# A change to a kernel

A Trainium2 kernel in Tile for eight cores. Each change is traced through the code before it is run; then its result is given, and at the end why.

## The inputs

From the reference program:

~~~python
D_MODEL = 1024
BATCH = 1
SEQ = 512
DEPTH = 1
MIX_WIDTH = D_MODEL
SGU_WIDTH = MIX_WIDTH // 2
SGU_HEADS = 4
SGU_HEAD_DIM = SGU_WIDTH // SGU_HEADS
SGU_CHUNK = 128
RET_WIDTH = MIX_WIDTH - SGU_WIDTH
RET_HEADS = 4
RET_HEAD_DIM = RET_WIDTH // RET_HEADS
RET_CHUNK = 128
ROPE_BASE = 10000.0
IN_WIDTH = 2 * SGU_WIDTH + 4 * RET_WIDTH
IN_SPLITS = (SGU_WIDTH, 2 * SGU_WIDTH, 2 * SGU_WIDTH + RET_WIDTH,
             2 * SGU_WIDTH + 2 * RET_WIDTH, 2 * SGU_WIDTH + 3 * RET_WIDTH)
PEER_HEADS = 8
PEER_N_KEYS = 128
PEER_N_EXPERTS = PEER_N_KEYS * PEER_N_KEYS
PEER_TOPK = 16
PEER_QUERY_DIM = 256
PEER_KEY_DIM = PEER_QUERY_DIM // 2
PEER_TOKEN_BLOCK = 128
LN_EPS = 1e-5
GN_EPS = 1e-5
DEEPNORM_ALPHA = (2.0 * DEPTH) ** 0.25
DEEPNORM_BETA = (8.0 * DEPTH) ** -0.25
kernel_name = "hybrid_sgu_retention_peer_deepnorm"
_drawn_inputs = setup_float32
def setup_float32(seed: int = 0) -> dict:
    key = jax.random.key(0)
    ks = jax.random.split(key, 20)
    f32 = jnp.float32
    nrm = lambda k, shape, scale: jax.random.normal(k, shape, f32) * scale
    base_decay = jnp.asarray(np.log(2.0 ** (5.0 + np.arange(RET_HEADS)) - 1.0), f32)
    return {
        "x": jax.random.normal(ks[0], (BATCH, SEQ, D_MODEL), f32),
        "w_in": nrm(ks[1], (DEPTH, D_MODEL, IN_WIDTH), D_MODEL ** -0.5),
        "sgu_ln_w": 1.0 + nrm(ks[2], (DEPTH, SGU_WIDTH), 0.02),
        "sgu_ln_b": nrm(ks[3], (DEPTH, SGU_WIDTH), 0.02),
        "sgu_w_s": nrm(ks[4], (DEPTH, SGU_HEADS, SGU_CHUNK, SGU_CHUNK), SGU_CHUNK ** -0.5),
        "sgu_b": 1.0 + nrm(ks[5], (DEPTH, SGU_HEADS, SGU_CHUNK), 0.02),
        "ret_decay_fwd": base_decay[None] + nrm(ks[6], (DEPTH, RET_HEADS), 0.05),
        "ret_decay_bwd": base_decay[None] + nrm(ks[7], (DEPTH, RET_HEADS), 0.05),
        "ret_gn_w": 1.0 + nrm(ks[8], (DEPTH, RET_WIDTH), 0.02),
        "w_out": nrm(ks[9], (DEPTH, MIX_WIDTH, D_MODEL), DEEPNORM_BETA * MIX_WIDTH ** -0.5),
        "ln1_w": 1.0 + nrm(ks[10], (DEPTH, D_MODEL), 0.02),
        "ln1_b": nrm(ks[11], (DEPTH, D_MODEL), 0.02),
        "peer_w_q": nrm(ks[12], (DEPTH, D_MODEL, PEER_HEADS * PEER_QUERY_DIM), D_MODEL ** -0.5),
        "peer_sub_keys": nrm(ks[13], (DEPTH, PEER_HEADS, 2, PEER_N_KEYS, PEER_KEY_DIM), PEER_KEY_DIM ** -0.5),
        "peer_u": nrm(ks[14], (DEPTH, PEER_N_EXPERTS, D_MODEL), D_MODEL ** -0.5),
        "peer_v": nrm(ks[15], (DEPTH, PEER_N_EXPERTS, D_MODEL), DEEPNORM_BETA),
        "ln2_w": 1.0 + nrm(ks[16], (DEPTH, D_MODEL), 0.02),
        "ln2_b": nrm(ks[17], (DEPTH, D_MODEL), 0.02),
    }
def setup_float32(seed=0):
    import zlib
    import numpy as np
    out = dict(_drawn_inputs(seed))
    spreads = {}
    factors = {'sgu_ln_w': 3.209,
     'sgu_ln_b': 3.275,
     'sgu_b': 3.139,
     'ret_gn_w': 3.358,
     'ln2_w': 2.855,
     'ln2_b': 2.874}
    for name, (base, spread) in spreads.items():
        noise = np.random.default_rng([zlib.crc32(name.encode()), seed]).standard_normal(out[name].shape)
        drawn = base * np.exp(spread * noise) if base else spread * noise
        out[name] = __import__('jax').numpy.asarray(drawn.astype(out[name].dtype))
    for name, factor in factors.items():
        out[name] = (out[name] * factor).astype(out[name].dtype)
    return out
def setup_inputs():
    return {k: jnp.asarray(v).astype(jnp.bfloat16) for k, v in setup_float32(0).items()}
~~~

## The kernel

This version passes the check below.

~~~python
import math
import numpy as np
import ml_dtypes
from concourse import mybir
import concourse.bass as bass
BF = mybir.dt.bfloat16
FP = mybir.dt.float16
F32 = mybir.dt.float32
I32 = mybir.dt.int32
U16 = mybir.dt.uint16
Alu = mybir.AluOpType
Act = mybir.ActivationFunctionType
AX = mybir.AxisListType
ALPHA = 2.0 ** 0.25
EPS = 1e-5
NWARM = 10
GROUP = [list(range(8))]
RECTS = ((0, 1, 16), (1, 1, 8), (2, 2, 5), (4, 4, 3), (8, 8, 1))
NCAND = sum(n * b for _, n, b in RECTS)
def input_shard_spec():
    all8 = ("core_a", "core_b", "hbm")
    head = ("core_a", "core_b")
    return {
        "sgu_w_s": (None, head, None, None),
        "sgu_b": (None, head, None),
        "sgu_ln_w": (None, head),
        "sgu_ln_b": (None, head),
        "ret_decay_fwd": (None, head),
        "ret_decay_bwd": (None, head),
        "ret_gn_w": (None, head),
        "peer_w_q": (None, None, all8),
        "peer_sub_keys": (None, all8, None, None, None),
        "peer_u": (None, all8, None),
        "peer_v": (None, all8, None),
    }
def _common_table():
    eye = np.eye(128, dtype=np.float32)
    p = np.arange(128)
    fold = 0.5 * ((p[:, None] % 64) == (p[None, :] % 64)).astype(np.float32)
    m = np.arange(32)
    sel = ((p[:, None] % 16) == (m[None, :] % 16)).astype(np.float32)
    hsel = np.zeros((128, 4, 2, 32), np.float32)
    for i in range(4):
        for h in range(2):
            hsel[:, i, h, :] = p[:, None] == (64 * h + 16 * i + m % 16)[None, :]
    fold4 = 0.25 * ((p[:, None] % 32) == (p[None, :] % 32)).astype(np.float32)
    iota2 = np.tile(np.arange(128, dtype=np.int32)[None, :], (128, 2))
    parts = [
        eye.astype(ml_dtypes.bfloat16).view(np.uint16),
        eye.astype(np.float16).view(np.uint16),
        sel.astype(ml_dtypes.bfloat16).view(np.uint16),
        hsel.reshape(128, 256).astype(np.float16).view(np.uint16),
        np.ascontiguousarray(fold).view(np.uint16),
        np.ascontiguousarray(fold4).view(np.uint16),
        np.ascontiguousarray(iota2).view(np.uint16),
    ]
    return np.ascontiguousarray(np.concatenate(parts, 1))
def _parity_table():
    rows = []
    p = np.arange(128)[:, None]
    c = np.arange(384)[None, :]
    inv = 10000.0 ** (-np.arange(64, dtype=np.float32) / 64.0)
    for par in range(2):
        own = np.arange(256) + 256 * par
        oth = np.arange(256) + 256 * (1 - par)
        pos = np.concatenate([own, oth]).astype(np.float32)
        ang = inv[:, None].astype(np.float32) * pos[None, :]
        cos = np.concatenate([np.cos(ang), np.cos(ang)], 0)
        sin = np.concatenate([-np.sin(ang), np.sin(ang)], 0)
        d_own = (c - p - 128).astype(np.float32)
        d_oth = d_own + 256 * (2 * par - 1)
        mask = np.where((np.arange(8) & 1) == par, 0.25, 0.0)[None, :].repeat(128, 0)
        rows.append(np.concatenate([cos, sin, d_own, d_oth, mask], 1).astype(np.float16))
    return np.ascontiguousarray(np.stack(rows).view(np.uint16))
def kernel(tc, ins, outs):
    nc = tc.nc
    out = outs[0]
    x, w_in, w_out = ins["x"], ins["w_in"], ins["w_out"]
    V, S, G, T = nc.vector, nc.scalar, nc.gpsimd, nc.tensor
    ct_dram = nc.inline_tensor(_common_table(), "common_tab")
    pt_dram = nc.inline_tensor(_parity_table(), "parity_tab")
    from contextlib import ExitStack
    with ExitStack() as es:
        es.enter_context(tc.manual_schedule(engines={mybir.EngineType.PE, mybir.EngineType.Activation, mybir.EngineType.DVE, mybir.EngineType.Pool, mybir.EngineType.SP}))
        sb = es.enter_context(tc.sbuf_pool(name="sb", bufs=1))
        sh = es.enter_context(tc.sbuf_pool(name="sh", bufs=4))
        uvp = es.enter_context(tc.sbuf_pool(name="uvp", bufs=8))
        wk = es.enter_context(tc.sbuf_pool(name="wk", bufs=2))
        pmm = es.enter_context(tc.psum_pool(name="pmm", bufs=5))
        ptp = es.enter_context(tc.psum_pool(name="ptp", bufs=2))
        pac = es.enter_context(tc.psum_pool(name="pac", bufs=1))
        def ps(shape, dt=F32, name="mm"):
            return pmm.tile(shape, dt, tag="mm", name=name)
        stR = sb.tile([128, 8, 4], F32, name="stR")
        adst = sb.tile([128, 8, 32], FP, name="adst")
        rdst = sb.tile([128, 8, 32], FP, name="rdst")
        hTc = [sb.tile([128, 8, 256], FP, name=f"hT{c}") for c in range(2)]
        seld = sb.tile([16, 8, 192], FP, name="seld")
        gd = [sb.tile([128, 8, 256], FP, name=f"gd{i}") for i in range(4)]
        rcv = [sb.tile([128, 1024], BF, name=f"rcv{i}") for i in range(4)]
        cc = es.enter_context(tc.collective(
            replica_groups=GROUP, sems=22,
            shared_outs=[t[:] for t in [stR, adst, rdst, *hTc, seld, *gd, *rcv]]))
        sem_i = [0]
        def send(dst, src, **kw):
            s = cc.sems[sem_i[0]]
            sem_i[0] += 1
            inc = cc.remote_dma_broadcast_einops(dst, src, remote_sem=s, **kw)
            cc.wait_inc(s, inc, acquire=[dst])
        pid = nc.sync.partition_id()
        par = pid % 2
        hcol = (pid >> 1).with_bounds(min_val=0, max_val=3) * 128
        ct = sb.tile([128, 1568], U16, name="ct")
        idb = ct[:, 0:128].bitcast(BF)
        idh = ct[:, 128:256].bitcast(FP)
        sel32 = ct[:, 256:288].bitcast(BF)
        hsel = ct[:, 288:544].bitcast(FP).rearrange("p (i h m) -> p i h m", i=4, h=2)
        fold = ct[:, 544:800].bitcast(F32)
        fold4 = ct[:, 800:1056].bitcast(F32)
        ci = ct[:, 1056:1568].bitcast(I32)
        iotx = sb.tile([128, 128, 8], FP, name="iotx")
        x2 = x[0].rearrange("(h a p) d -> h p a d", h=2, p=128)
        nc.scalar.dma_start(out=ct[:], in_=ct_dram[:, :])
        xn = [sh.tile([128, 2, 1024], BF, tag="zx", name=f"xn{h}") for h in range(2)]
        nc.sync.dma_start(out=xn[0][:], in_=x2[bass.ds(par, 1)][0])
        nc.sync.dma_start(out=xn[1][:], in_=x2[bass.ds(1 - par, 1)][0])
        W = [sh.tile([128, 768], BF, tag="uw", bufs=16, name=f"W{d}") for d in range(8)]
        pt = sb.tile([128, 1800], FP, name="pt")
        dec = sb.tile([128, 2], BF, name="dec")
        nc.scalar.dma_start(out=dec[:, 0:1], in_=ins["ret_decay_fwd"][:, :].to_broadcast([128, 1]))
        nc.scalar.dma_start(out=dec[:, 1:2], in_=ins["ret_decay_bwd"][:, :].to_broadcast([128, 1]))
        for d in range(8):
            nc.sync.dma_start(
                out=W[d][:].rearrange("p (s c) -> p s c", s=6),
                in_=w_in[0, d * 128:(d + 1) * 128, :].rearrange("p (s c) -> p s c", s=6)[:, :, bass.ds(hcol, 128)])
            if d == 3:
                nc.sync.dma_start(out=pt[:], in_=pt_dram[bass.ds(par, 1)][0].bitcast(FP))
        cosT, sinT = pt[:, 0:512], pt[:, 512:1024]
        mask8 = pt[:, 1792:1800]
        wsn = sb.tile([128, 128], BF, name="wsn")
        vecs = sb.tile([128, 3, 128], BF, name="vecs")
        bs = sb.tile([128, 1], BF, name="bs")
        skn = sb.tile([128, 2, 128], BF, name="skn")
        for k, n in enumerate(("sgu_ln_w", "sgu_ln_b", "ret_gn_w")):
            nc.sync.dma_start(out=vecs[:, k, :], in_=ins[n][:, :].to_broadcast([128, 128]))
        nc.sync.dma_start(out=wsn[:], in_=ins["sgu_w_s"][0, 0])
        nc.sync.dma_start(out=bs[:], in_=ins["sgu_b"][0].rearrange("h l -> l h"))
        wo = [sh.tile([128, 2, 1024], BF, tag="wg", name=f"wo{c}") for c in range(4)]
        un = [uvp.tile([128, 2, 1024], BF, tag="uv", name=f"u{c}") for c in range(8)]
        def load_wo(c):
            nc.sync.dma_start(out=wo[c][:], in_=w_out[0, c * 256:(c + 1) * 256, :].rearrange("(k p) n -> p k n", p=128))
        uv = ins["peer_u"][0].rearrange("(e p) d -> p e d", p=128)
        vv = ins["peer_v"][0].rearrange("(e p) d -> p e d", p=128)
        def load_u(c):
            nc.sync.dma_start(out=un[c][:], in_=uv[:, c * 2:(c + 1) * 2, :])
        xo = sb.tile([128, 512], BF, name="xo")
        xa = sb.tile([128, 512], FP, name="xa")
        ln1 = sb.tile([128, 2, 512], BF, name="ln1")
        ln2 = sb.tile([128, 2, 256], BF, name="ln2")
        wq = sb.tile([128, 8, 256], BF, name="wq")
        x_r = x[0].rearrange("(p r j) d -> r p j d", p=2, r=8)
        def gate(dst, src):
            V.tensor_copy(dst, src)
        load_wo(0)
        wz = sb.tile([128, 512], BF, name="wz")
        V.memset(wz[:], 0.0)
        lnsc = sb.tile([128, 1], F32, name="lnsc")
        V.memset(lnsc[:], math.log(128.0 ** -0.5))
        mhalf = sb.tile([128, 2], F32, name="mhalf")
        V.memset(mhalf[:], -0.5)
        ceps = sb.tile([128, 2], F32, name="ceps")
        V.memset(ceps[:, 0:1], 0.0)
        V.memset(ceps[:, 1:2], EPS)
        wp = pac.tile([128, 512], F32, name="wp", tag="acc")
        def warm(n):
            for _ in range(n):
                T.matmul(wp[:], wz[:, 0:128], wz[:], start=True, stop=True)
        warm(NWARM)
        G.iota(iotx[:], [[1, 128], [0, 8]], base=0, channel_multiplier=0, allow_small_or_imprecise_dtypes=True)
        S.preload_act_table_set("natural_log_exp_and_others")
        xTt = [sh.tile([128, 4, 512], BF, tag="zx", name=f"xT{g}") for g in range(2)]
        def xTd(d, lo, n):
            return xTt[d // 4][:, d % 4, lo:lo + n]
        for a in range(4):
            for g in range(2):
                p_ = ptp.tile([128, 4, 128], BF, tag="tp", name="xtp")
                for k in range(4):
                    T.transpose(p_[:, k, :], xn[a // 2][:, a % 2, (g * 4 + k) * 128:(g * 4 + k + 1) * 128], idb)
                (V.tensor_copy if g else S.copy)(xTt[g][:, :, a * 128:(a + 1) * 128], p_[:])
            warm(2)
        dx = sb.tile([128, 2], F32, name="dx")
        V.tensor_copy(dx[:], dec[:])
        dneg = sb.tile([128, 2], F32, name="dneg")
        V.scalar_tensor_tensor(dneg[:], dx[:], -1.0, dx[:], Alu.mult, Alu.min)
        de = sb.tile([128, 2], F32, name="de")
        S.activation(de[:], dneg[:], Act.Exp)
        dl = sb.tile([128, 2], F32, name="dl")
        S.activation(dl[:], de[:], Act.Ln, bias=1.0)
        lg = sb.tile([128, 2], F32, name="lg")
        V.scalar_tensor_tensor(lg[:], dx[:], 0.0, dl[:], Alu.min, Alu.subtract)
        nlb = sb.tile([128, 1], F32, name="nlb")
        V.tensor_scalar(nlb[:], lg[:, 1:2], -1.0, None, Alu.mult)
        ex = wk.tile([128, 768], F32, name="ex", tag="sx", bufs=1)
        V.tensor_scalar(ex[:], pt[:, 1024:1792], nlb[:], None, Alu.mult)
        V.scalar_tensor_tensor(ex[:], pt[:, 1024:1792], lg[:, 0:1], ex[:], Alu.mult, Alu.min)
        Dm = sb.tile([128, 2, 384], FP, name="Dm")
        S.activation(Dm[:].rearrange("p a c -> p (a c)"), ex[:], Act.Exp, bias=lnsc[:])
        S.preload_act_table_set("gelu_and_others")
        gnw = sb.tile([128, 128], FP, name="gnw")
        rs = sb.tile([128, 2], F32, name="rs")
        t2 = sb.tile([128, 128], FP, name="t2")
        wsT = sb.tile([128, 128], BF, name="wsT")
        skT = sb.tile([128, 256], BF, name="skT")
        def w_view(d, sl):
            return W[d][:].rearrange("p (a b) -> p a b", a=3)[:, sl, :]
        nat = [ps([128, 512], name=f"nat{t}") for t in range(2)]
        kT_ps = ps([128, 512], name="kT")
        qT_ps = ps([128, 256], name="qT")
        vo_ps = ps([128, 2, 128], name="vo")
        for d in range(8):
            fl = dict(start=d == 0, stop=d == 7)
            for t in range(2):
                T.matmul(nat[t][:], xTd(d, t * 128, 128), w_view(d, slice(0, 3, 2)), **fl)
            T.matmul(kT_ps[:], W[d][:, 384:512], xTd(d, 0, 512), **fl)
            T.matmul(qT_ps[:], W[d][:, 256:384], xTd(d, 0, 256), **fl)
        for t in range(2):
            for d in range(8):
                T.matmul(vo_ps[:, t, :], xTd(d, (2 + t) * 128, 128), W[d][:, 512:640], start=d == 0, stop=d == 7)
        p_ = ptp.tile([128, 128], BF, tag="tp", name="wstp")
        T.transpose(p_[:], wsn[:], idb)
        guv = sb.tile([128, 2, 256], FP, name="guv")
        rv = sb.tile([128, 4, 128], FP, name="rv")
        th = sb.tile([128, 2, 128], FP, name="th")
        rgc = sb.tile([128, 2, 128], FP, name="rgc")
        sg = sb.tile([128, 2, 128], FP, name="sg")
        kr = sb.tile([128, 512], FP, name="kr")
        qr = sb.tile([128, 256], FP, name="qr")
        ksw = sb.tile([128, 512], FP, name="ksw")
        qsw = sb.tile([128, 256], FP, name="qsw")
        mv = sb.tile([128, 2, 2], F32, name="mv")
        st = sb.tile([128, 2, 2], F32, name="st")
        b6s = [wk.tile([128, 6], F32, name="b6") for t in range(2)]
        for t in range(2):
            S.activation(guv[:, t, :], nat[t][:, 0:256], Act.Gelu)
            V.bn_stats(b6s[t][:], guv[:, t, 128:256])
        S.copy(ksw[0:64, :], kT_ps[64:128, :])
        S.copy(ksw[64:128, :], kT_ps[0:64, :])
        S.copy(qsw[0:64, :], qT_ps[64:128, :])
        S.copy(qsw[64:128, :], qT_ps[0:64, :])
        for t in range(2):
            S.copy(rv[:, t, :], nat[t][:, 256:384])
        S.copy(rv[:, 2:4, :], vo_ps[:])
        S.copy(wsT[:], p_[:])
        for t in range(2):
            S.activation(th[:, t, :], nat[t][:, 384:512], Act.Tanh, scale=0.5)
            S.copy(rgc[:, t, :], nat[t][:, 384:512])
        for t in range(2):
            V.bn_aggr(mv[:, t, :], b6s[t][:])
        V.tensor_tensor(st[:, :, 1], mv[:, :, 0], mv[:, :, 0], Alu.mult)
        V.tensor_copy(st[:, :, 0], mv[:, :, 0])
        V.scalar_tensor_tensor(st[:, :, 1], st[:, :, 1], EPS, mv[:, :, 1], Alu.add, Alu.add)
        send(stR[:], st[:].rearrange("p a b -> p (a b)"), repeat="R p f -> S p R f")
        warm(4)
        for src, dst, sw, n in ((kT_ps, kr, ksw, 512), (qT_ps, qr, qsw, 256)):
            V.tensor_tensor(dst[:], src[:], cosT[:, 0:n], Alu.mult)
            V.tensor_tensor(sw[:], sw[:], sinT[:, 0:n], Alu.mult)
            V.tensor_tensor(dst[:], dst[:], sw[:], Alu.add)
        s_ps = []
        for m in range(4):
            p_ = ps([128, 256], name="rs_ps")
            T.matmul(p_[:], kr[:, m * 128:(m + 1) * 128], qr[:], start=True, stop=True)
            s_ps.append(p_)
        warm(4)
        for c in (1, 2, 3):
            gate(wo[c][0:1, 0, 0:1], stR[0:1, 0, 0:1])
            load_wo(c)
        for h in range(2):
            nc.sync.dma_start(out=xo[h * 64:(h + 1) * 64, :], in_=x_r[bass.ds(pid, 1)][0, :, :, h * 512:(h + 1) * 512])
        for k, n in enumerate(("ln1_w", "ln1_b")):
            for h in range(2):
                nc.sync.dma_start(out=ln1[h * 64:(h + 1) * 64, k, :], in_=ins[n][:, h * 512:(h + 1) * 512].to_broadcast([64, 512]))
        nc.sync.dma_start(out=skn[:], in_=ins["peer_sub_keys"][0, 0].rearrange("t n k -> n t k"))
        load_u(0)
        stm = sb.tile([128, 8, 4], F32, name="stm")
        V.tensor_tensor(stm[:], stR[:], mask8.unsqueeze(2).to_broadcast([128, 8, 4]), Alu.mult)
        sts = sb.tile([128, 2, 2], F32, name="sts")
        V.tensor_reduce(sts[:].rearrange("p a b -> p (a b)"), stm[:].rearrange("p r f -> p f r"), AX.X, Alu.add)
        svar = sb.tile([128, 2], F32, name="svar")
        V.tensor_tensor(svar[:], sts[:, :, 0], sts[:, :, 0], Alu.mult)
        V.tensor_tensor(svar[:], sts[:, :, 1], svar[:], Alu.subtract)
        def rstd(name, var, n):
            r = sb.tile([128, n], F32, name=name)
            G.tensor_tensor(r[:], var, mhalf[:, 0:n], Alu.pow)
            return r
        gw = sb.tile([128, 2, 128], FP, name="gw")
        gc = sb.tile([128, 2, 128], FP, name="gc")
        bc2 = lambda ap: ap.unsqueeze(1).to_broadcast([128, 2, 128])
        G.tensor_tensor(gw[:], guv[:, :, 0:128], bc2(vecs[:, 0, :]), Alu.mult)
        srs = rstd("srs", svar[:], 2)
        V.tensor_scalar(gnw[:], vecs[:, 2, :], 0.5, None, Alu.mult)
        sd = sb.tile([128, 4, 256], FP, name="sd")
        for m in range(4):
            lo = 128 - 128 * (m % 2)
            V.tensor_tensor(sd[:, m, :], s_ps[m][:], Dm[:, m // 2, lo:lo + 256], Alu.mult)
        xh = sb.tile([128, 2, 128], FP, name="xh")
        for t in range(2):
            V.tensor_scalar(xh[:, t, :], guv[:, t, 128:256], sts[:, t, 0:1], srs[:, t:t + 1], Alu.subtract, Alu.mult)
        V.tensor_reduce(rs[:, 0:1], wsn[:], AX.X, Alu.add)
        V.tensor_copy(rs[:, 1:2], bs[:])
        V.tensor_scalar(t2[:], vecs[:, 1, :], rs[:, 0:1], rs[:, 1:2], Alu.mult, Alu.add)
        G.tensor_tensor(sg[:], th[:], rgc[:], Alu.mult)
        G.tensor_tensor(sg[:], sg[:], rgc[:], Alu.add)
        G.tensor_tensor(sg[:], sg[:], bc2(gnw[:]), Alu.mult)
        G.tensor_tensor(gc[:], guv[:, :, 0:128], bc2(t2[:]), Alu.mult)
        o_ps = ps([128, 2, 128], name="o_ps")
        for t in range(2):
            for m in range(4):
                T.matmul(o_ps[:, t, :], sd[:, m, t * 128:(t + 1) * 128], rv[:, m, :], start=m == 0, stop=m == 3)
        pm = ps([128, 256], name="pm")
        T.matmul(pm[:], wsT[:], xh[:].rearrange("p t c -> p (t c)"), start=True, stop=True)
        warm(6)
        mvr = sb.tile([128, 2, 2], F32, name="mvr")
        b6s = [wk.tile([128, 6], F32, name="b6r") for t in range(2)]
        for t in range(2):
            V.bn_stats(b6s[t][:], o_ps[:, t, :])
        for t in range(2):
            V.bn_aggr(mvr[:, t, :], b6s[t][:])
        rv2 = sb.tile([128, 2], F32, name="rv2")
        V.tensor_scalar(rv2[:], mvr[:, :, 1], EPS, None, Alu.add)
        rr = rstd("rr", rv2[:], 2)
        on = sb.tile([128, 2, 128], FP, name="on")
        for t in range(2):
            V.scalar_tensor_tensor(on[:, t, :], o_ps[:, t, :], mvr[:, t, 0:1], sg[:, t, :], Alu.subtract, Alu.mult)
        a_ = sb.tile([128, 2, 128], FP, name="a_")
        V.tensor_tensor(a_[:], pm[:].rearrange("p (t c) -> p t c", t=2), gw[:], Alu.mult)
        V.tensor_tensor(a_[:], a_[:], gc[:], Alu.add)
        for t in range(2):
            V.tensor_scalar(on[:, t, :], on[:, t, :], rr[:, t:t + 1], None, Alu.mult)
        aT = sb.tile([128, 256], FP, name="aT")
        q_ = ptp.tile([128, 2, 128], FP, tag="tp", name="atp")
        for t in range(2):
            T.transpose(q_[:, t, :], a_[:, t, :], idh)
        S.copy(aT[:], q_[:].rearrange("p a b -> p (a b)"))
        send(adst[:], aT[:].rearrange("p (s f) -> p s f", s=8), rearrange="R p S f -> S p R f")
        rT = sb.tile([128, 256], FP, name="rT")
        q_ = ptp.tile([128, 2, 128], FP, tag="tp", name="rtp")
        for t in range(2):
            T.transpose(q_[:, t, :], on[:, t, :], idh)
        V.tensor_copy(rT[:], q_[:].rearrange("p a b -> p (a b)"))
        send(rdst[:], rT[:].rearrange("p (s f) -> p s f", s=8), rearrange="R p S f -> S p R f")
        V.tensor_scalar(xa[:], xo[:], ALPHA, None, Alu.mult)
        uT = [None] * 16
        def u_transposes(e):
            uT[e] = sh.tile([128, 8, 128], BF, tag="uw", bufs=16, name=f"uT{e}")
            for g in range(2):
                p_ = ptp.tile([128, 4, 128], BF, tag="tp", name="utp")
                for k in range(4):
                    dd = g * 4 + k
                    T.transpose(p_[:, k, :], un[e // 2][:, e % 2, dd * 128:(dd + 1) * 128], idb)
                S.copy(uT[e][:, g * 4:(g + 1) * 4, :], p_[:])
        p_ = ptp.tile([128, 2, 128], BF, tag="tp", name="sktp")
        for k in range(2):
            T.transpose(p_[:, k, :], skn[:, k, :], idb)
        S.copy(skT[:], p_[:].rearrange("p a b -> p (a b)"))
        gate(wq[0:1, 0, 0:1], rdst[0:1, 0, 0:1])
        nc.sync.dma_start(out=wq[:], in_=ins["peer_w_q"][0].rearrange("(k p) n -> p k n", p=128))
        for c in (1, 2):
            load_u(c)
        pmix = pac.tile([128, 512], F32, name="pmix", tag="acc")
        for h in range(2):
            T.matmul(pmix[h * 64:(h + 1) * 64, :], idh[:, h * 64:(h + 1) * 64], xa[:], start=True, stop=False)
        for k in range(8):
            src = adst if k < 4 else rdst
            hh = (k % 4) * 2
            for h in range(2):
                T.matmul(pmix[h * 64:(h + 1) * 64, :], src[:, hh:hh + 2, :], wo[k // 2][:, k % 2, h * 512:(h + 1) * 512], start=False, stop=k == 7)
        u_transposes(0)
        u_transposes(1)
        def ln_stats(y):
            b6 = wk.tile([128, 6], F32, name="lb6")
            ss = wk.tile([128, 2], F32, name="lss")
            V.bn_stats(b6[:], y)
            V.bn_aggr(ss[:], b6[:])
            V.scalar_tensor_tensor(ss[:, 1:2], ss[:, 0:1], ss[:, 0:1], ss[:, 1:2], Alu.mult, Alu.add)
            return ss
        def ln_center(nm, y, ss, fmat, w, n):
            pf_ = ps([128, 2], name="lnf")
            T.matmul(pf_[:], fmat, ss[:], start=True, stop=True)
            s2 = wk.tile([128, 2], F32, name="ls2")
            V.tensor_tensor(s2[:], pf_[:], ceps[:], Alu.add)
            var = wk.tile([128, 1], F32, name="lvar")
            V.scalar_tensor_tensor(var[:], s2[:, 0:1], s2[:, 0:1], s2[:, 1:2], Alu.mult, Alu.subtract, reverse1=True)
            r = rstd(nm + "r", var[:], 1)
            tt = wk.tile([128, n], F32, name="ltt", tag="ltt", bufs=1)
            V.scalar_tensor_tensor(tt[:], y, s2[:, 0:1], w, Alu.subtract, Alu.mult)
            return tt, r
        hn = sb.tile([128, 512], FP, name="hn")
        ha = sb.tile([128, 512], FP, name="ha")
        ss1 = ln_stats(pmix[:])
        tt1, r1 = ln_center("l1", pmix[:], ss1, fold, ln1[:, 0, :], 512)
        u_transposes(2)
        hTo = sb.tile([128, 2, 2, 2, 64], FP, name="hTo")
        for c in range(2):
            cs = slice(c * 256, (c + 1) * 256)
            V.scalar_tensor_tensor(hn[:, cs], tt1[:, cs], r1[:], ln1[:, 1, cs], Alu.mult, Alu.add)
            p_ = ptp.tile([128, 2, 128], FP, tag="tp", name="htp")
            for k in range(2):
                T.transpose(p_[:, k, :], hn[:, (c * 2 + k) * 128:(c * 2 + k + 1) * 128], idh)
            S.copy(hTo[:, c].rearrange("p b h t -> p (b h t)"), p_[:].rearrange("p b n -> p (b n)"))
            send(hTc[c][:], hTo[:, c].rearrange("p b h t -> p (b h t)"), repeat="R p f -> S p R f")
        V.tensor_scalar(ha[:], hn[:], ALPHA, None, Alu.mult)
        for e in (3, 4, 5):
            u_transposes(e)
        def hTd(d):
            k, h = d % 4, d // 4
            return hTc[k // 2][:, :, ((k % 2) * 2 + h) * 64:((k % 2) * 2 + h + 1) * 64]
        DORD = (0, 4, 1, 5, 2, 6, 3, 7)
        gate(un[3][0:1, 0, 0:1], hTc[1][0:1, 0, 0:1])
        for c in range(3, 8):
            load_u(c)
        for k, n in enumerate(("ln2_w", "ln2_b")):
            for f in range(4):
                nc.sync.dma_start(out=ln2[f * 32:(f + 1) * 32, k, :], in_=ins[n][:, f * 256:(f + 1) * 256].to_broadcast([32, 256]))
        qh = sb.tile([128, 2, 4, 8, 16], FP, name="qh")
        q_ps = [ps([128, 512], name="q_ps") for p in range(2)]
        for c in range(2):
            for p in range(2):
                for d in DORD[c * 4:c * 4 + 4]:
                    T.matmul(q_ps[p][:], wq[:, d, p * 128:(p + 1) * 128], hTd(d), start=d == 0, stop=d == 7)
        for i in (0, 2):
            for p in range(2):
                (V.tensor_copy if p else S.copy)(qh[:, p, i:i + 2], q_ps[p][:].rearrange("p (r i j) -> p i r j", r=8, i=4)[:, i:i + 2])
        qv = qh[:].rearrange("p c i r j -> p c i (r j)")
        VV = sb.tile([128, 4, 2, 2, 16], F32, name="VV")
        for i in range(4):
            p_ = ps([128, 256], name="s_ps")
            for p in range(2):
                T.matmul(p_[:, p * 128:(p + 1) * 128], qv[:, p, i], skT[:, p * 128:(p + 1) * 128], start=True, stop=True)
            sc = wk.tile([128, 256], I32, name="sc")
            V.scalar_tensor_tensor(sc[:], p_[:].bitcast(I32), -128, ci, Alu.bitwise_and, Alu.bitwise_or)
            for p in range(2):
                s_ = sc[:, p * 128:(p + 1) * 128].bitcast(F32)
                V.max(VV[:, i, 0, p, 0:8], s_)
                s2_ = wk.tile([128, 128], F32, name="srep")
                V.match_replace(s2_[:], VV[:, i, 0, p, 0:8], s_, -3e38)
                V.max(VV[:, i, 0, p, 8:16], s2_[:])
        ixi = sb.tile([128, 4, 2, 16], I32, name="ixi")
        V.tensor_scalar(ixi[:], VV[:, :, 0].bitcast(I32), 127, None, Alu.bitwise_and)
        V.tensor_scalar(VV[:, :, 1, 0, :], ixi[:, :, 0, :], 128.0, 4096.0, Alu.mult, Alu.add)
        V.tensor_copy(VV[:, :, 1, 1, :], ixi[:, :, 1, :])
        cand = sb.tile([128, 8, NCAND], F32, name="cand")
        v8 = VV[:].rearrange("p i k q n -> p (i k) q n")
        off = 0
        for a0, na, nb in RECTS:
            V.tensor_tensor(
                cand[:, :, off:off + na * nb].rearrange("p k (a b) -> p k a b", a=na),
                v8[:, :, 0, a0:a0 + na].unsqueeze(3).to_broadcast([128, 8, na, nb]),
                v8[:, :, 1, 0:nb].unsqueeze(2).to_broadcast([128, 8, na, nb]), Alu.add)
            off += na * nb
        c4 = cand[:].rearrange("p (i k) c -> p i k c", k=2)
        top = sb.tile([128, 4, 16], F32, name="top")
        rep = sb.tile([128, 4, NCAND], F32, name="rep")
        for i in range(4):
            V.max(top[:, i, 0:8], c4[:, i, 0, :])
        cm = sb.tile([128, 4, NCAND], F32, name="cm")
        V.tensor_tensor(cm[:], c4[:, :, 0, :], top[:, :, 0:1].to_broadcast([128, 4, NCAND]), Alu.subtract)
        for i in range(4):
            V.match_replace(rep[:, i, :], top[:, i, 0:8], c4[:, i, 0, :], -3e38)
            V.max(top[:, i, 8:16], rep[:, i, :])
            V.match_replace(rep[:, i, :], top[:, i, 8:16], rep[:, i, :], -3e38)
        Q = sb.tile([128, 4, NCAND], F32, name="Q")
        Qh = Q[:].bitcast(FP).rearrange("p i (c t) -> p i c t", t=2)
        Qu = Q[:].bitcast(U16).rearrange("p i (c t) -> p i c t", t=2)
        V.scalar_tensor_tensor(Qu[:, :, :, 1], rep[:], -2e38, c4[:, :, 1, :], Alu.is_lt, Alu.mult)
        sel = sb.tile([128, 4, 16], F32, name="sel")
        rep2 = sb.tile([128, 4, NCAND], F32, name="rep2")
        sdt = sb.tile([128, 4, 3, 16], FP, name="sdt")
        def select():
            S.activation(Qh[:, :, :, 0], cm[:], Act.Exp)
            for i in range(4):
                V.max(sel[:, i, 0:8], Q[:, i, :])
                V.match_replace(rep2[:, i, :], sel[:, i, 0:8], Q[:, i, :], 0.0)
                V.max(sel[:, i, 8:16], rep2[:, i, :])
            selh = sel[:].bitcast(FP).rearrange("p i (c t) -> p i c t", t=2)[:, :, :, 0]
            selu = sel[:].bitcast(U16).rearrange("p i (c t) -> p i c t", t=2)[:, :, :, 1]
            Z = sb.tile([128, 4], F32, name="Z")
            V.tensor_reduce(Z[:], selh, AX.X, Alu.add)
            rz = sb.tile([128, 4], F32, name="rz")
            V.reciprocal(rz[:], Z[:])
            ii = sb.tile([128, 2, 4, 16], U16, name="ii")
            V.tensor_scalar(ii[:, 0], selu, 7, None, Alu.logical_shift_right)
            V.tensor_scalar(ii[:, 1], selu, 127, None, Alu.bitwise_and)
            V.tensor_scalar(sdt[:, :, 0, :], ii[:, 0], 32, None, Alu.subtract)
            V.tensor_copy(sdt[:, :, 1, :], ii[:, 1])
            V.tensor_tensor(sdt[:, :, 2, :], selh, rz[:].unsqueeze(2).to_broadcast([128, 4, 16]), Alu.mult)
            send(seld[:], sdt[:].rearrange("p i k n -> p (i k n)"), rearrange="R (S j) f -> S j R f")
        Zt = [sh.tile([128, 16, 8, 16], FP, tag="zx", name=f"Z{i}") for i in range(4)]
        def mm1(e):
            p_ = ps([128, 8, 4, 16], name="e_ps")
            for d in DORD:
                T.matmul(p_[:].rearrange("p r i j -> p (r i j)"), uT[e][:, d, :], hTd(d), start=d == 0, stop=d == 7)
            for i in range(4):
                S.activation(Zt[i][:, e], p_[:, :, i, :], Act.Gelu)
        selT = sb.tile([128, 3, 64], FP, name="selT")
        sv = sb.tile([16, 12, 8, 16], FP, name="sv")
        def sel_transposes():
            V.tensor_copy(sv[:], seld[:].rearrange("j h (a n) -> j a h n", n=16))
            p_ = ptp.tile([128, 3, 64], FP, tag="tp", name="setp")
            for i in range(4):
                for k in range(3):
                    T.transpose(p_[:, k, i * 16:(i + 1) * 16], sv[:, i * 3 + k].rearrange("j h n -> j (h n)"), idh[0:16, 0:16])
            V.tensor_copy(selT[:], p_[:])
        def gates(i):
            g_ = sh.tile([128, 8, 16, 16], FP, tag="wg", name=f"gs{i}")
            for b in range(2):
                A = wk.tile([128, 128, 8], FP, name="Aoh")
                B = wk.tile([128, 128, 8], FP, name="Boh")
                bt = lambda k: selT[:, k, i * 16 + b * 8:i * 16 + b * 8 + 8].unsqueeze(1).to_broadcast([128, 128, 8])
                V.tensor_tensor(B[:], iotx[:], bt(1), Alu.is_equal)
                V.tensor_tensor(A[:], iotx[:], bt(0), Alu.is_equal)
                V.tensor_tensor(A[:], A[:], bt(2), Alu.mult)
                for q in range(2):
                    p_ = ps([128, 4, 128], name="g_ps")
                    for c in range(4):
                        T.matmul(p_[:, c, :], B[:, :, q * 4 + c], A[:, :, q * 4 + c], start=True, stop=True)
                    j0 = b * 8 + q * 4
                    S.copy(g_[:].rearrange("p s e j -> p (s e) j")[:, :, j0:j0 + 4].rearrange("p n j -> p j n"), p_[:])
            send(gd[i][:], g_[:].rearrange("p s e j -> p s (e j)"), rearrange="R p S f -> S p R f")
        vn = []
        for e in range(16):
            if 6 <= e + 3 < 16:
                u_transposes(e + 3)
            mm1(e)
            if e % 2:
                t = uvp.tile([128, 2, 1024], BF, tag="uv", name=f"v{e // 2}")
                nc.sync.dma_start(out=t[:], in_=vv[:, e - 1:e + 1, :])
                vn.append(t)
            if e == 3:
                select()
            if e == 6:
                sel_transposes()
            if e in (7, 9, 11, 13):
                gates((e - 7) // 2)
        for i, c in ((0, 0), (1, 0), (2, 0), (0, 1), (1, 1), (2, 1), (3, 0), (3, 1)):
            if True:
                zs = slice(c * 8, (c + 1) * 8)
                V.tensor_tensor(Zt[i][:, zs], Zt[i][:, zs], gd[i][:].rearrange("p r (e j) -> p e r j", e=16)[:, zs], Alu.mult)
        o_r = out[0].rearrange("(p r k j) d -> p k j r d", p=2, r=8, k=2)
        tails = {}
        def mm2(i, h, last):
            ob = wk.tile([128, 512], BF, name="ob")
            p_ = ps([128, 512], name="o_ps")
            for e in range(16):
                T.matmul(p_[:], Zt[i][:, e].rearrange("p r j -> p (r j)"), vn[e // 2][:, e % 2, h * 512:(h + 1) * 512], start=e == 0, stop=e == 15)
            if last:
                V.tensor_copy(ob[:, 0:224], p_[:, 0:224])
                S.copy(ob[:, 224:512], p_[:, 224:512])
            else:
                S.copy(ob[:], p_[:])
            send(rcv[i][:, h * 512:(h + 1) * 512], ob[:], rearrange="R (S j) f -> S (R j) f")
        def tail_sum(i):
            pf = pac.tile([128, 256], F32, name="pf", tag="acc")
            for f in range(4):
                T.matmul(pf[f * 32:(f + 1) * 32, :], hsel[:, i, f // 2, :], ha[:, (f % 2) * 256:(f % 2 + 1) * 256], start=True, stop=False)
            for f in range(4):
                T.matmul(pf[f * 32:(f + 1) * 32, :], sel32, rcv[i][:, f * 256:(f + 1) * 256], start=False, stop=True)
            tails[i] = (pf, ln_stats(pf[:]))
        def tail_out(i):
            pf, ss = tails[i]
            tt, r = ln_center(f"l2{i}", pf[:], ss, fold4, ln2[:, 0, :], 256)
            ob2 = wk.tile([128, 256], BF, name="ob2")
            V.scalar_tensor_tensor(ob2[:], tt[:], r[:], ln2[:, 1, :], Alu.mult, Alu.add)
            fin = gd[i][:].bitcast(BF)
            send(fin, ob2[:], repeat="R p f -> S p R f")
            for f in range(4):
                eng = nc.scalar if (f % 2 and i == 3) else nc.sync
                eng.dma_start(out=o_r[i // 2, i % 2][:, :, f * 256:(f + 1) * 256], in_=fin[f * 32:f * 32 + 16])
        for i in range(4):
            for h in range(2):
                mm2(i, h, i == 3 and h == 1)
                if i and h == 0:
                    tail_sum(i - 1)
                if i and h == 1:
                    tail_out(i - 1)
        tail_sum(3)
        tail_out(3)
~~~

## The check

Each version is built for the chip and then run in the instruction-level simulator with its race detector on. The run must end, and the outputs must be finite and agree with the reference within bounds. A version can fail by a data race, a semaphore race, a deadlock, NaN or inf, wrong values, a read of memory that it has not written, or a refusal by the build. The simulator fills memory that was never written with NaN and refuses most reads of bytes that still belong to an earlier tile. Tile gives a tile its slot at its first write; tiles of one tag take their slots in the order in which the code first writes them, while other ready work may be reordered; a deadlock over slots is found when the kernel is built.

## Change 1, to the kernel above

~~~diff
--- before.py
+++ after.py
@@ -138,13 +138,10 @@
         cosT, sinT = pt[:, 0:512], pt[:, 512:1024]
         mask8 = pt[:, 1792:1800]
         wsn = sb.tile([128, 128], BF, name="wsn")
-        vecs = sb.tile([128, 3, 128], BF, name="vecs")
-        bs = sb.tile([128, 1], BF, name="bs")
+        vecs = sb.tile([128, 2, 128], BF, name="vecs")
+        bs = sb.tile([1, 128], BF, name="bs")
+        gnb = sb.tile([128, 1], BF, name="gnb")
         skn = sb.tile([128, 2, 128], BF, name="skn")
-        for k, n in enumerate(("sgu_ln_w", "sgu_ln_b", "ret_gn_w")):
-            nc.sync.dma_start(out=vecs[:, k, :], in_=ins[n][:, :].to_broadcast([128, 128]))
-        nc.sync.dma_start(out=wsn[:], in_=ins["sgu_w_s"][0, 0])
-        nc.sync.dma_start(out=bs[:], in_=ins["sgu_b"][0].rearrange("h l -> l h"))
         wo = [sh.tile([128, 2, 1024], BF, tag="wg", name=f"wo{c}") for c in range(4)]
         un = [uvp.tile([128, 2, 1024], BF, tag="uv", name=f"u{c}") for c in range(8)]
         def load_wo(c):
@@ -160,8 +157,13 @@
         wq = sb.tile([128, 8, 256], BF, name="wq")
         x_r = x[0].rearrange("(p r j) d -> r p j d", p=2, r=8)
         def gate(dst, src):
-            V.tensor_copy(dst, src)
+            G.tensor_copy(dst, src)
         load_wo(0)
+        nc.sync.dma_start(out=wsn[:], in_=ins["sgu_w_s"][0, 0])
+        for k, n in enumerate(("sgu_ln_w", "sgu_ln_b")):
+            nc.sync.dma_start(out=vecs[:, k, :], in_=ins[n][:, :].to_broadcast([128, 128]))
+        nc.sync.dma_start(out=bs[:], in_=ins["sgu_b"][0])
+        nc.sync.dma_start(out=gnb[:], in_=ins["ret_gn_w"][:, :].rearrange("a c -> c a"))
         wz = sb.tile([128, 512], BF, name="wz")
         V.memset(wz[:], 0.0)
         lnsc = sb.tile([128, 1], F32, name="lnsc")
@@ -203,12 +205,13 @@
         ex = wk.tile([128, 768], F32, name="ex", tag="sx", bufs=1)
         V.tensor_scalar(ex[:], pt[:, 1024:1792], nlb[:], None, Alu.mult)
         V.scalar_tensor_tensor(ex[:], pt[:, 1024:1792], lg[:, 0:1], ex[:], Alu.mult, Alu.min)
-        Dm = sb.tile([128, 2, 384], FP, name="Dm")
-        S.activation(Dm[:].rearrange("p a c -> p (a c)"), ex[:], Act.Exp, bias=lnsc[:])
+        Dm = sb.tile([128, 4, 256], FP, name="Dm")
+        for m in range(2):
+            S.activation(Dm[:, m:4:2, :], ex[:].rearrange("p (a c) -> p a c", a=2)[:, :, 128 - 128 * m:384 - 128 * m], Act.Exp, bias=lnsc[:])
         S.preload_act_table_set("gelu_and_others")
-        gnw = sb.tile([128, 128], FP, name="gnw")
-        rs = sb.tile([128, 2], F32, name="rs")
-        t2 = sb.tile([128, 128], FP, name="t2")
+        gnw = sb.tile([128, 1], F32, name="gnw")
+        ones = sb.tile([1, 128], BF, name="ones")
+        V.memset(ones[:], 1.0)
         wsT = sb.tile([128, 128], BF, name="wsT")
         skT = sb.tile([128, 256], BF, name="skT")
         def w_view(d, sl):
@@ -229,6 +232,8 @@
         p_ = ptp.tile([128, 128], BF, tag="tp", name="wstp")
         T.transpose(p_[:], wsn[:], idb)
         guv = sb.tile([128, 2, 256], FP, name="guv")
+        guT = sb.tile([128, 256], FP, name="guT")
+        p2_ = ptp.tile([128, 2, 128], FP, tag="tp", name="gutp")
         rv = sb.tile([128, 4, 128], FP, name="rv")
         th = sb.tile([128, 2, 128], FP, name="th")
         rgc = sb.tile([128, 2, 128], FP, name="rgc")
@@ -251,28 +256,30 @@
             S.copy(rv[:, t, :], nat[t][:, 256:384])
         S.copy(rv[:, 2:4, :], vo_ps[:])
         S.copy(wsT[:], p_[:])
+        S.copy(guT[:], p2_[:].rearrange("p a b -> p (a b)"))
         for t in range(2):
             S.activation(th[:, t, :], nat[t][:, 384:512], Act.Tanh, scale=0.5)
             S.copy(rgc[:, t, :], nat[t][:, 384:512])
+        for t in range(2):
+            T.transpose(p2_[:, t, :], guv[:, t, 0:128], idh)
         for t in range(2):
             V.bn_aggr(mv[:, t, :], b6s[t][:])
         V.tensor_tensor(st[:, :, 1], mv[:, :, 0], mv[:, :, 0], Alu.mult)
         V.tensor_copy(st[:, :, 0], mv[:, :, 0])
         V.scalar_tensor_tensor(st[:, :, 1], st[:, :, 1], EPS, mv[:, :, 1], Alu.add, Alu.add)
         send(stR[:], st[:].rearrange("p a b -> p (a b)"), repeat="R p f -> S p R f")
+        V.tensor_scalar(gnw[:], gnb[:], 0.5, None, Alu.mult)
         warm(4)
         for src, dst, sw, n in ((kT_ps, kr, ksw, 512), (qT_ps, qr, qsw, 256)):
             V.tensor_tensor(dst[:], src[:], cosT[:, 0:n], Alu.mult)
             V.tensor_tensor(sw[:], sw[:], sinT[:, 0:n], Alu.mult)
             V.tensor_tensor(dst[:], dst[:], sw[:], Alu.add)
-        s_ps = []
+        s_ps = [ps([128, 2, 256], name="rs_ps") for _ in range(2)]
         for m in range(4):
-            p_ = ps([128, 256], name="rs_ps")
-            T.matmul(p_[:], kr[:, m * 128:(m + 1) * 128], qr[:], start=True, stop=True)
-            s_ps.append(p_)
+            T.matmul(s_ps[m // 2][:, m % 2, :], kr[:, m * 128:(m + 1) * 128], qr[:], start=True, stop=True)
         warm(4)
+        gate(wo[1][0:1, 0, 0:1], stR[0:1, 0, 0:1])
         for c in (1, 2, 3):
-            gate(wo[c][0:1, 0, 0:1], stR[0:1, 0, 0:1])
             load_wo(c)
         for h in range(2):
             nc.sync.dma_start(out=xo[h * 64:(h + 1) * 64, :], in_=x_r[bass.ds(pid, 1)][0, :, :, h * 512:(h + 1) * 512])
@@ -280,7 +287,6 @@
             for h in range(2):
                 nc.sync.dma_start(out=ln1[h * 64:(h + 1) * 64, k, :], in_=ins[n][:, h * 512:(h + 1) * 512].to_broadcast([64, 512]))
         nc.sync.dma_start(out=skn[:], in_=ins["peer_sub_keys"][0, 0].rearrange("t n k -> n t k"))
-        load_u(0)
         stm = sb.tile([128, 8, 4], F32, name="stm")
         V.tensor_tensor(stm[:], stR[:], mask8.unsqueeze(2).to_broadcast([128, 8, 4]), Alu.mult)
         sts = sb.tile([128, 2, 2], F32, name="sts")
@@ -292,32 +298,26 @@
             r = sb.tile([128, n], F32, name=name)
             G.tensor_tensor(r[:], var, mhalf[:, 0:n], Alu.pow)
             return r
-        gw = sb.tile([128, 2, 128], FP, name="gw")
-        gc = sb.tile([128, 2, 128], FP, name="gc")
-        bc2 = lambda ap: ap.unsqueeze(1).to_broadcast([128, 2, 128])
-        G.tensor_tensor(gw[:], guv[:, :, 0:128], bc2(vecs[:, 0, :]), Alu.mult)
         srs = rstd("srs", svar[:], 2)
-        V.tensor_scalar(gnw[:], vecs[:, 2, :], 0.5, None, Alu.mult)
-        sd = sb.tile([128, 4, 256], FP, name="sd")
-        for m in range(4):
-            lo = 128 - 128 * (m % 2)
-            V.tensor_tensor(sd[:, m, :], s_ps[m][:], Dm[:, m // 2, lo:lo + 256], Alu.mult)
-        xh = sb.tile([128, 2, 128], FP, name="xh")
-        for t in range(2):
-            V.tensor_scalar(xh[:, t, :], guv[:, t, 128:256], sts[:, t, 0:1], srs[:, t:t + 1], Alu.subtract, Alu.mult)
-        V.tensor_reduce(rs[:, 0:1], wsn[:], AX.X, Alu.add)
-        V.tensor_copy(rs[:, 1:2], bs[:])
-        V.tensor_scalar(t2[:], vecs[:, 1, :], rs[:, 0:1], rs[:, 1:2], Alu.mult, Alu.add)
         G.tensor_tensor(sg[:], th[:], rgc[:], Alu.mult)
         G.tensor_tensor(sg[:], sg[:], rgc[:], Alu.add)
-        G.tensor_tensor(sg[:], sg[:], bc2(gnw[:]), Alu.mult)
-        G.tensor_tensor(gc[:], guv[:, :, 0:128], bc2(t2[:]), Alu.mult)
+        vm = sb.tile([128, 2, 128], FP, name="vm")
+        for t in range(2):
+            V.scalar_tensor_tensor(vm[:, t, :], guv[:, t, 128:256], sts[:, t, 0:1], vecs[:, 0, :], Alu.subtract, Alu.mult)
+        sd = sb.tile([128, 4, 256], FP, name="sd")
+        for m in range(2):
+            V.tensor_tensor(sd[:, 2 * m:2 * m + 2, :], s_ps[m][:], Dm[:, 2 * m:2 * m + 2, :], Alu.mult)
+        xh = sb.tile([128, 2, 128], FP, name="xh")
+        for t in range(2):
+            V.scalar_tensor_tensor(xh[:, t, :], vm[:, t, :], srs[:, t:t + 1], vecs[:, 1, :], Alu.mult, Alu.add)
         o_ps = ps([128, 2, 128], name="o_ps")
         for t in range(2):
             for m in range(4):
                 T.matmul(o_ps[:, t, :], sd[:, m, t * 128:(t + 1) * 128], rv[:, m, :], start=m == 0, stop=m == 3)
-        pm = ps([128, 256], name="pm")
-        T.matmul(pm[:], wsT[:], xh[:].rearrange("p t c -> p (t c)"), start=True, stop=True)
+        pm = ps([128, 2, 128], name="pm")
+        for t in range(2):
+            T.matmul(pm[:, t, :], xh[:, t, :], wsT[:], start=True, stop=False)
+            T.matmul(pm[:, t, :], ones[:], bs[:], start=False, stop=True)
         warm(6)
         mvr = sb.tile([128, 2, 2], F32, name="mvr")
         b6s = [wk.tile([128, 6], F32, name="b6r") for t in range(2)]
@@ -328,25 +328,20 @@
         rv2 = sb.tile([128, 2], F32, name="rv2")
         V.tensor_scalar(rv2[:], mvr[:, :, 1], EPS, None, Alu.add)
         rr = rstd("rr", rv2[:], 2)
+        aT = sb.tile([128, 256], FP, name="aT")
+        V.tensor_tensor(aT[:], pm[:].rearrange("p t l -> p (t l)"), guT[:], Alu.mult)
+        send(adst[:], aT[:].rearrange("p (s f) -> p s f", s=8), rearrange="R p S f -> S p R f")
         on = sb.tile([128, 2, 128], FP, name="on")
         for t in range(2):
             V.scalar_tensor_tensor(on[:, t, :], o_ps[:, t, :], mvr[:, t, 0:1], sg[:, t, :], Alu.subtract, Alu.mult)
-        a_ = sb.tile([128, 2, 128], FP, name="a_")
-        V.tensor_tensor(a_[:], pm[:].rearrange("p (t c) -> p t c", t=2), gw[:], Alu.mult)
-        V.tensor_tensor(a_[:], a_[:], gc[:], Alu.add)
         for t in range(2):
             V.tensor_scalar(on[:, t, :], on[:, t, :], rr[:, t:t + 1], None, Alu.mult)
-        aT = sb.tile([128, 256], FP, name="aT")
-        q_ = ptp.tile([128, 2, 128], FP, tag="tp", name="atp")
-        for t in range(2):
-            T.transpose(q_[:, t, :], a_[:, t, :], idh)
-        S.copy(aT[:], q_[:].rearrange("p a b -> p (a b)"))
-        send(adst[:], aT[:].rearrange("p (s f) -> p s f", s=8), rearrange="R p S f -> S p R f")
         rT = sb.tile([128, 256], FP, name="rT")
         q_ = ptp.tile([128, 2, 128], FP, tag="tp", name="rtp")
         for t in range(2):
             T.transpose(q_[:, t, :], on[:, t, :], idh)
-        V.tensor_copy(rT[:], q_[:].rearrange("p a b -> p (a b)"))
+        warm(6)
+        V.tensor_scalar(rT[:], q_[:].rearrange("p a b -> p (a b)"), gnw[:], None, Alu.mult)
         send(rdst[:], rT[:].rearrange("p (s f) -> p s f", s=8), rearrange="R p S f -> S p R f")
         V.tensor_scalar(xa[:], xo[:], ALPHA, None, Alu.mult)
         uT = [None] * 16
@@ -364,16 +359,17 @@
         S.copy(skT[:], p_[:].rearrange("p a b -> p (a b)"))
         gate(wq[0:1, 0, 0:1], rdst[0:1, 0, 0:1])
         nc.sync.dma_start(out=wq[:], in_=ins["peer_w_q"][0].rearrange("(k p) n -> p k n", p=128))
-        for c in (1, 2):
+        for c in (0, 1, 2):
             load_u(c)
         pmix = pac.tile([128, 512], F32, name="pmix", tag="acc")
-        for h in range(2):
-            T.matmul(pmix[h * 64:(h + 1) * 64, :], idh[:, h * 64:(h + 1) * 64], xa[:], start=True, stop=False)
-        for k in range(8):
-            src = adst if k < 4 else rdst
-            hh = (k % 4) * 2
+        for k in (0, 1, 2, 3, None, 4, 5, 6, 7):
             for h in range(2):
-                T.matmul(pmix[h * 64:(h + 1) * 64, :], src[:, hh:hh + 2, :], wo[k // 2][:, k % 2, h * 512:(h + 1) * 512], start=False, stop=k == 7)
+                if k is None:
+                    T.matmul(pmix[h * 64:(h + 1) * 64, :], idh[:, h * 64:(h + 1) * 64], xa[:], start=False, stop=False)
+                    continue
+                src = adst if k < 4 else rdst
+                hh = (k % 4) * 2
+                T.matmul(pmix[h * 64:(h + 1) * 64, :], src[:, hh:hh + 2, :], wo[k // 2][:, k % 2, h * 512:(h + 1) * 512], start=k == 0, stop=k == 7)
         u_transposes(0)
         u_transposes(1)
         def ln_stats(y):
@@ -398,7 +394,6 @@
         ha = sb.tile([128, 512], FP, name="ha")
         ss1 = ln_stats(pmix[:])
         tt1, r1 = ln_center("l1", pmix[:], ss1, fold, ln1[:, 0, :], 512)
-        u_transposes(2)
         hTo = sb.tile([128, 2, 2, 2, 64], FP, name="hTo")
         for c in range(2):
             cs = slice(c * 256, (c + 1) * 256)
@@ -409,7 +404,7 @@
             S.copy(hTo[:, c].rearrange("p b h t -> p (b h t)"), p_[:].rearrange("p b n -> p (b n)"))
             send(hTc[c][:], hTo[:, c].rearrange("p b h t -> p (b h t)"), repeat="R p f -> S p R f")
         V.tensor_scalar(ha[:], hn[:], ALPHA, None, Alu.mult)
-        for e in (3, 4, 5):
+        for e in (2, 3, 4):
             u_transposes(e)
         def hTd(d):
             k, h = d % 4, d // 4
@@ -528,7 +523,7 @@
             send(gd[i][:], g_[:].rearrange("p s e j -> p s (e j)"), rearrange="R p S f -> S p R f")
         vn = []
         for e in range(16):
-            if 6 <= e + 3 < 16:
+            if 5 <= e + 3 < 16:
                 u_transposes(e + 3)
             mm1(e)
             if e % 2:
~~~

### Trace

1. Inventory, in diff order.
 - `vecs` shrinks to two rows, `bs` becomes `[1,128]`, `gnb` `[128,1]` is new; their loads and that of `wsn` move after `load_wo(0)`.
 - `gate` moves from Vector to Pool.
 - `Dm` becomes `[128,4,256]`, written by two strided exps.
 - `gnw` becomes `[128,1]` F32, `ones` `[1,128]` is new, `rs` and `t2` go.
 - `guT` (SBUF) and `p2_` (PSUM, tag `tp`, 2 slots) are new, with one ScalarE copy and two transposes.
 - `s_ps` becomes two one-bank tiles of tag `mm`.
 - One gate remains for `wo`; `load_u(0)` moves later.
 - `gw`, `gc`, `bc2`, `a_` and the `atp` transposes go; `vm` appears; `xh`, `pm` and `aT` are computed differently.
 - `rT` is scaled by `gnw`, with a new `warm(6)`.
 - The order of `pmix` matmuls changes.
 - `u_transposes(2..5)` are redistributed.

2. Loads. `sgu_b[0]` is one head by 128 on this shard, which fits `bs [1,128]`. `ret_gn_w[:, :]` is `[1,128]`, rearranged to `[128,1]`, which fits `gnb`. `vecs[:, k, :]` is filled for k = 0, 1, and the later reads name only `vecs[:, 0, :]` and `vecs[:, 1, :]`. No read of row 2 survives, since the old `gnw` line is deleted. All of these loads are written in the code before their readers.

3. Gates on Pool. `G.tensor_copy` touches `wo[1]`, `wq`, `un[3]`, `stR`, `rdst` and `hTc[1]`, all SBUF. The Trainium skill's bar on GpSimd is on PSUM, so these operands are legal. With only `wo[1]` gated, are `wo[2]` and `wo[3]` safe? Tag `wg` has 4 slots and `wo` has 4 tiles, so those loads take fresh slots; the gate was pacing. `gs0` reuses a slot only after the `pmix` readers of `wo[0]`.

4. `Dm`. For m = 0 the source columns are 128:384, for m = 1 they are 0:256; destinations are `Dm[:, 0::2]` and `Dm[:, 1::2]`, each `[128,2,256]`. Entry 2a+m holds block a at offset 128−128m. The old code used `Dm[:, m // 2, lo:lo+256]` with lo = 128−128(m%2), so indices 0, 1, 2, 3 get the same values. The new `sd` line pairs `s_ps[m]` with `Dm[:, 2m:2m+2]`; shapes agree at `[128,2,256]`.

5. `guT` and `p2_`. The lines in code order are:
 - `p2_ = ptp.tile([128, 2, 128], FP, tag="tp", name="gutp")`, which gives no slot yet;
 - `S.copy(wsT[:], p_[:])`;
 - `S.copy(guT[:], p2_[:].rearrange("p a b -> p (a b)"))`;
 - two trips of `Tanh` and the `rgc` copy;
 - `T.transpose(p2_[:, t, :], guv[:, t, 0:128], idh)` for t = 0, 1.

 Question: does anything write `p2_` before the copy? Between the `tile()` call and the copy, the printed lines write `guv`, `b6s`, `ksw`, `qsw`, `rv` and `wsT`, and none names `p2_`. The PE's preceding `tp` write is `T.transpose(p_[:], wsn[:], idb)`, into the different tile `wstp`.

6. Could the copy nevertheless wait for the transposes, as they run on another engine? Dependences are recorded as each instruction is traced. At the copy, the access history of `p2_` is empty, so there is no RAW edge. When the transposes are traced they find an earlier reader, which gives them a WAR edge: PE waits for ScalarE, the reverse of what the data needs. `manual_schedule` lists Activation and PE, so the written order stands on each queue as well.

7. What would the copy find? A tile takes its slot at its first write, and `p2_` has had none, so the copy names bytes the tile has never filled. The `tp` slots were last used by the eight `xtp` tiles and `wstp`. Any bank chosen holds either an earlier tile's bytes or nothing written for `p2_`. Both are refused as a read. For t = 0 and t = 1 alike, the full 256 columns are affected. `guT` then feeds `V.tensor_tensor(aT[:], pm..., guT[:], Alu.mult)` and `send(adst...)`, so the result is not dead. This is a definite fault on every schedule.

8. Could it become a deadlock instead? The transposes need the copy; the copy needs no event from them, because no RAW edge exists. `wstp` is released by the `wsT` copy. No cycle appears in the printed edges, though how the builder handles a read of a slotless tile is not printed.

9. SGU matmuls. `xh[:, t, :]` is `[m, c]` stationary, `wsT` is `[m, l]` moving, so `pm[c, l]`. The bias matmul has K = 1 with `ones [1,128]` and `bs [1,128]`, giving `bs[l]` on each row c. Both land in one bank; `start=True` for t = 1 clears bits after t = 0's group is finished, and clears bits only. `ones` is memset earlier. Values: `vm` is (v−mean)·w, `xh` is vm·rstd+b, which equals the layer norm before mixing; the old `t2` row sum carried the same term. Layout `[c, (t l)]` agrees with the old transposed `aT`.

10. `s_ps`. A `[128,2,256]` F32 tile is 2048 bytes, exactly a bank. m = 0 and m = 1 share it, each a complete one-matmul group on its own columns, so the second `start` loses nothing. With 5 `mm` slots and 5 tiles (`nat` twice, `kT`, `qT`, `vo`) ahead, the two new tiles wait for readers of those tiles, which are all earlier in the code.

11. `rT`. `gnw` is per channel and `q_` has channels on partitions, so `gnw[:]` as a `[128,1]` scalar is correct. It is written from `gnb` after the first `send`, well before use. The added `warm(6)` writes `wp` before `pmix` first writes the `acc` tag.

12. `pmix`. Each h has `start=k == 0` on partitions 64h to 64h+63, two whole quadrants, so one half does not clear the other. The `xa` matmul now accumulates with `start=False` between k = 3 and k = 4; the sum is unchanged.

13. u transposes. Before the loop 0 to 4 are done; in the loop e = 2 gives 5, e = 3 gives 6, e = 12 gives 15. `mm1(5)` comes three trips after transpose 5. `v2`, allocated at e = 5, takes the slot of `u2`, whose last reader is transpose 5 at e = 2. That closes.

14. Weighing. Everything except step 5 holds up. The copy of `p2_` stands ahead of the only writes to it, certain on every schedule. The forecast is a refused read of memory not yet written under that tile; a refusal by the builder for the slotless read is the lesser possibility.

Verdict before the run: it reads memory that it has not written, or goes out of bounds (chance of passing: 3 in 100).

### Result

The version read memory that it had not written, or went out of bounds.

~~~text
concourse.bass_interp.WorkerFailure: Worker process crashed during simulation: 1 (exit code 1), 2 (exit code 1), 3 (exit code 1), 4 (exit code 1), 5 (exit code 1), 6 (exit code 1), 7 (exit code 1), 8 (exit code 1)
Worker 1 raised RuntimeError: Attempt to read data for psum tensor gutp_353 (id: 16) accessed memory that's potentially conflicting with
- xtp_264 (line 188, id: 9)
(The other workers' errors are in this exception's `raised`, and on stderr.)
~~~

## Trying a fix

Step 5 found this fault: worker 1's message names the read of `gutp_353` (id 16), which is `p2_`, over bytes still belonging to `xtp_264` (line 188, id 9), an earlier `tp` tile. The repair must put both transposes before the `guT` copy; moving that copy suffices.

~~~diff
--- before.py
+++ after.py
@@ -257,5 +257,4 @@
         S.copy(rv[:, 2:4, :], vo_ps[:])
         S.copy(wsT[:], p_[:])
-        S.copy(guT[:], p2_[:].rearrange("p a b -> p (a b)"))
         for t in range(2):
             S.activation(th[:, t, :], nat[t][:, 384:512], Act.Tanh, scale=0.5)
@@ -263,4 +262,5 @@
         for t in range(2):
             T.transpose(p2_[:, t, :], guv[:, t, 0:128], idh)
+        S.copy(guT[:], p2_[:].rearrange("p a b -> p (a b)"))
         for t in range(2):
             V.bn_aggr(mv[:, t, :], b6s[t][:])
~~~

Both transposes now fill all 256 columns before the copy is traced, so ScalarE waits for TensorE. The transposes need only `guv`, `idh` and a `tp` slot freed by an earlier `xtp` copy, so no cycle arises. The first `s_ps` tiles wait for readers of earlier `mm` tiles, none of which waits for the copy. What remains is a fault in the rewritten mixing or gates that the early stop hid; steps 9 to 13 make that less likely. Chance of passing: 88 in 100.

The patched version passed the check.

The patched version passed, so both transposes before the copy suffice; it was not run on a chip. The patch cures the fault: `guT` now takes what the transposes wrote. It keeps all of the change and gives up only the copy's place ahead of the `Tanh` and `rgc` work on ScalarE. Raising the two transposes to between the `guv` writes and the copy's old place would also mend it.

## Why change 1 failed

The rule comes from the check: most reads of bytes that still belong to an earlier tile are refused, and a tile gets its slot at its first write. Before the change, the `atp` transposes stood ahead of `S.copy(aT[:], ...)`, so that copy read a filled tile.

A chip would be harmed too (not run). By the code, `guT` would take old PSUM contents into the product `aT`, and `send(adst[:], ...)` distributes it.

The trace in hindsight. The forecast before the run was right. Steps 5 to 7 decided it, and the run bears out the read that they found.

Of step 7's "Both are refused as a read", the run shows the refusal for bytes of an earlier tile. The "nothing written" case cannot arise here, since nine tiles went through the two `tp` slots before.

The result settles step 8's doubt and step 14's lesser possibility: the build went through, and the simulation stopped on the read. The patched version keeps the other changes examined, and its pass bears out the conclusion of steps 9 to 13 in the simulator.

To carry over. When a change adds a tile or moves its first read, check that the lines that write the bytes stand before the line that reads them in the code, whichever engines run them, because Tile draws the dependence from the order in which accesses are traced.
